# A change to a kernel

A Trainium2 kernel in raw Bass. Each change is traced through the code before it is run; then its result is given, and at the end why.

## The inputs

From the reference program:

~~~python
D_MODEL = 1024
BATCH = 1
SEQ = 1024
DEPTH = 1
CHUNK = 64
RNN_WIDTH = 1024
RNN_HEADS = 8
RNN_HEAD_DIM = RNN_WIDTH // RNN_HEADS
CONV_WIDTH = 4
LRU_C = 8.0
SGU_WIDTH = 1024
SGU_GROUPS = 8
SGU_GROUP_DIM = SGU_WIDTH // SGU_GROUPS
SGU_BLOCK = 2 * CHUNK
D_FF = 3 * D_MODEL
FFN_CONV_WIDTH = 3
N_BRANCHES = 2
N_MOD = 6
EPS = 1e-6
IN_COLS = 2 * RNN_WIDTH + 2 * SGU_WIDTH + N_BRANCHES * D_MODEL
kernel_name = "hybrid_rglru_sgu_convffn_block"
_drawn_inputs = setup_inputs
def setup_inputs(seed: int = 0) -> dict:
    key = jax.random.key(seed)
    ks = jax.random.split(key, 26)
    def nrm(k, shape, scale):
        return jax.random.normal(k, shape, jnp.float32) * scale
    a_c = jax.random.uniform(ks[12], (DEPTH, RNN_WIDTH), jnp.float32, 0.9, 0.999)
    s = a_c ** (1.0 / LRU_C)
    lru_lambda = jnp.log(s) - jnp.log1p(-s)
    return {
        "x": nrm(ks[0], (BATCH, SEQ, D_MODEL), 1.0),
        "c": nrm(ks[1], (BATCH, D_MODEL), 1.0),
        "w_ada": nrm(ks[2], (DEPTH, D_MODEL, N_MOD * D_MODEL), D_MODEL ** -0.5),
        "b_ada": nrm(ks[3], (DEPTH, N_MOD * D_MODEL), 0.02),
        "norm_mix_g": 1.0 + nrm(ks[4], (DEPTH, D_MODEL), 0.05),
        "w_in": nrm(ks[5], (DEPTH, D_MODEL, IN_COLS), D_MODEL ** -0.5),
        "rnn_conv_w": nrm(ks[6], (DEPTH, CONV_WIDTH, RNN_WIDTH), CONV_WIDTH ** -0.5),
        "rnn_conv_b": nrm(ks[7], (DEPTH, RNN_WIDTH), 0.02),
        "lru_w_a": nrm(ks[8], (DEPTH, RNN_HEADS, RNN_HEAD_DIM, RNN_HEAD_DIM), RNN_HEAD_DIM ** -0.5),
        "lru_b_a": nrm(ks[9], (DEPTH, RNN_WIDTH), 0.02),
        "lru_w_x": nrm(ks[10], (DEPTH, RNN_HEADS, RNN_HEAD_DIM, RNN_HEAD_DIM), RNN_HEAD_DIM ** -0.5),
        "lru_b_x": nrm(ks[11], (DEPTH, RNN_WIDTH), 0.02),
        "lru_lambda": lru_lambda,
        "sgu_ln_g": 1.0 + nrm(ks[13], (DEPTH, SGU_WIDTH), 0.05),
        "sgu_ln_b": nrm(ks[14], (DEPTH, SGU_WIDTH), 0.02),
        "sgu_w_s": nrm(ks[15], (DEPTH, SGU_GROUPS, SGU_BLOCK, SGU_BLOCK), SGU_BLOCK ** -0.5),
        "sgu_b_s": 1.0 + nrm(ks[16], (DEPTH, SGU_GROUPS, SGU_BLOCK), 0.1),
        "w_branch_a": nrm(ks[17], (DEPTH, RNN_WIDTH, D_MODEL), RNN_WIDTH ** -0.5),
        "w_branch_b": nrm(ks[18], (DEPTH, SGU_WIDTH, D_MODEL), SGU_WIDTH ** -0.5),
        "w_out": nrm(ks[19], (DEPTH, D_MODEL, D_MODEL), D_MODEL ** -0.5),
        "norm_ffn_g": 1.0 + nrm(ks[20], (DEPTH, D_MODEL), 0.05),
        "w_up": nrm(ks[21], (DEPTH, D_MODEL, 2 * D_FF), D_MODEL ** -0.5),
        "ffn_conv_w": nrm(ks[22], (DEPTH, FFN_CONV_WIDTH, 2 * D_FF), FFN_CONV_WIDTH ** -0.5),
        "ffn_conv_b": nrm(ks[23], (DEPTH, 2 * D_FF), 0.02),
        "w_down": nrm(ks[24], (DEPTH, D_FF, D_MODEL), D_FF ** -0.5),
        "norm_final_g": 1.0 + nrm(ks[25], (D_MODEL,), 0.05),
    }
def setup_inputs(seed=0):
    import zlib
    import numpy as np
    out = dict(_drawn_inputs(seed))
    spreads = {}
    factors = {'lru_b_a': 38.301,
     'lru_b_x': 8.0,
     'sgu_ln_g': 6.996,
     'sgu_ln_b': 28.588,
     'ffn_conv_b': 6.072,
     'rnn_conv_b': 3.577,
     'sgu_b_s': 3.564,
     'norm_ffn_g': 2.725}
    for name, (base, spread) in spreads.items():
        noise = np.random.default_rng([zlib.crc32(name.encode()), seed]).standard_normal(out[name].shape)
        drawn = base * np.exp(spread * noise) if base else spread * noise
        out[name] = __import__('jax').numpy.asarray(drawn.astype(out[name].dtype))
    for name, factor in factors.items():
        out[name] = (out[name] * factor).astype(out[name].dtype)
    return out
~~~

## The kernel

This version passes the check below. Parts that the changes do not touch are left out, as marked.

~~~python
from contextlib import ExitStack
import concourse.bass as bass
from concourse import mybir
F32 = mybir.dt.float32
F32R = mybir.dt.float32r
ALU = mybir.AluOpType
ACT = mybir.ActivationFunctionType
AX = mybir.AxisListType.X
P = 128
HALF = 512
EPS = 1e-6
LRU_C = 8.0
def build(nc, a, out):
    _, S, D = a["x"].shape
    KT = D // P
    NB = S // P
# ... lines 17 to 19 left out
    assert S == 2 * HALF and KT == 8 and G == KT and FT % KT == 0 and a["lru_w_a"].shape[2] == P
# ... lines 21 to 54 left out
    with ExitStack() as ctx:
# ... lines 56 to 59 left out
        TILE = 4 * S
        OFF = {}
        at = BASE
        for name, size in (("H", 8 * 2 * TILE), ("Y", 8 * 2 * TILE), ("X", 8 * TILE),
                           ("WRAW", 2 * TILE), ("WSP", 4 * TILE), ("T", 4 * TILE), ("BD", 3 * KB),
# ... lines 65 to 68 left out
        def place(name, shape, dt, region, offset=0):
            return nc.alloc_sbuf_tensor_at(name, [P] + shape, dt, offset=OFF[region] + offset)
        QUAD = 8 * HALF * 4
        KH = KT // 2
        HALF_OP = KH * P * 4
        def quad(name, region, offset):
            return place(name, [2, KH, HALF], F32R, region, offset)
        yq = place("yq", [4, 2, KH, HALF], F32R, "Y")
        b11, b21, b22, b12 = (yq[:, i, :, :, :] for i in range(4))
        t1q, t2q, t3q = (quad(n, "H", i * QUAD) for i, n in enumerate(("t1q", "t2q", "t3q")))
        t4q = quad("t4q", "Y", 3 * QUAD)
        t1w, t2w, t3w = (place(n, [KH, HALF], F32, "H", i * QUAD + QUAD // 2) for i, n in enumerate(("t1w", "t2w", "t3w")))
        raw = [place(f"raw{i}", [KH, P], F32, r, o) for i, (r, o) in enumerate(
            [("WRAW", i * HALF_OP) for i in range(4)] + [("T", 0), ("T", HALF_OP)])]
        wop = [place(f"wop{i}", [2, KH, P], F32R, "WSP", 2 * i * HALF_OP) for i in range(4)]
        snap_p1 = place("snap_p1", [HALF], F32, "T", 3 * TILE)
        snap_p5 = place("snap_p5", [HALF], F32, "T", 3 * TILE + 4 * HALF)
        snap_u2 = place("snap_u2", [HALF], F32, "BD")
        snap_u2r = place("snap_u2r", [HALF], F32, "T", 2 * TILE)
        xtok = place("xtok", [NB, D], F32, "Y")
        ada_w = [place(f"ada_w{i}", [KT, HALF], F32, r, o * QUAD) for i, (r, o) in enumerate(
            [("H", 0), ("Y", 3), ("H", 1), ("Y", 2)])]
        x0T = place("x0T", [KT, S], F32, "H", 2 * QUAD)
        tn = place("tn", [KT, S], F32, "X")
        sq0 = place("sq0", [S], F32, "T", 1 * TILE)
        prow = place("prow", [4, P], F32, "T", 2 * TILE)
        diag0 = place("diag0", [NB, P], F32, "T", 3 * TILE)
        mod_row = place("mod_row", [HALF], F32, "T", 2 * TILE + 4 * HALF)
        rbc0 = place("rbc0", [S], F32, "T", 1 * TILE)
        part_acc = [place(f"part_acc{i}", [HALF], F32, r, o + i % 2 * 4 * HALF) for i, (r, o) in enumerate(
            [("WSP", 3 * TILE), ("WSP", 3 * TILE), ("T", 3 * TILE), ("T", 3 * TILE)])]
        xc_split = place("xc_split", [2, S], F32R, "X")
        xc = [place(f"xc{i}", [S], F32, "X", (3 - i) * TILE) for i in range(2)]
        gg = [place(f"gg{i}", [S], F32, "X", (4 + i) * TILE) for i in range(2)]
        th, m2 = (place(n, [S], F32, "X", (6 + i) * TILE) for i, n in enumerate(("th", "m2")))
        la_a = place("la_a", [S], F32, "H", 3 * QUAD)
        ti = [place(f"ti{i}", [S], F32, "H", 3 * QUAD + (1 + i) * TILE) for i in range(2)]
        bd_raw = place("bd_raw", [2, P], F32, "BD")
        bd_split = place("bd_split", [2, 2, P], F32R, "BD", 2 * P * 4)
        vv = place("vv", [KT, S], F32, "X")
        tg = [place(f"tg{i}", [S], F32, "T", (1 + i) * TILE) for i in range(2)]
        ws_raw = place("ws_raw", [G, P], F32, "T", 1 * TILE)
        vstage = place("vstage", [G, P], F32, "H", 3 * QUAD)
        sbias = place("sbias", [G, P], F32, "H", 3 * QUAD + TILE)
        vhat = place("vhat", [G, P], F32, "H", 3 * QUAD + 2 * TILE)
        wsT = place("wsT", [G, P], F32, "H", 3 * QUAD + 3 * TILE)
        ya_split = place("ya_split", [KT, 2, S], F32R, "H")
        ya_raw = [place("ya_raw0", [KH, S], F32, "H", 3 * QUAD), place("ya_raw1", [KH, S], F32, "Y")]
        yb_split = [place(f"yb_split{k}", [2, S], F32R, "Y", ((1 + k // 2) % 4) * QUAD + k % 2 * 2 * TILE) for k in range(KT)]
        merged_split = place("merged_split", [KT, 2, S], F32R, "H")
        xT = place("xT", [KT, S], F32, "X")
        mt = place("mt", [S], F32, "T", 3 * TILE)
        ada_ring = [[place("ada_ring0", [D], F32, "X", 6 * TILE), place("ada_ring1", [D], F32, "T", 3 * TILE)],
                    [place(f"ada_ring{2 + i}", [D], F32, "H", 3 * QUAD + i * TILE) for i in range(2)]]
        ada_acc = [place("ada_acc0", [D], F32, "X", 7 * TILE), place("ada_acc1", [D], F32, "H", 3 * QUAD + 2 * TILE)]
        n22, n12 = (place(n, [KH, HALF], F32, "H", (i + 1) * QUAD) for i, n in enumerate(("n22", "n12")))
        HID_AT = [("H", 3 * QUAD), ("H", 3 * QUAD + QUAD // 2), ("T", TILE), ("H", 0)]
        hid = [place(f"hid{i}", [2, S], F32R, r, o) for i, (r, o) in enumerate(HID_AT)]
        hidw = [place(f"hidw{i}", [2, S], F32, r, o) for i, (r, o) in enumerate(HID_AT)]
        part_b = [place(f"part_b{i}", [2, HALF], F32R, r, o) for i, (r, o) in enumerate(HID_AT)]
        part_t = [place(f"part_t{i}", [2, HALF], F32R, r, o) for i, (r, o) in enumerate(HID_AT)]
        raw_t = [place(f"raw_t{i}", [2, HALF], F32, r, o) for i, (r, o) in enumerate(HID_AT)]
        part_3 = [place(f"part_3{i}", [2, HALF], F32R, r, o + TILE) for i, (r, o) in enumerate(HID_AT)]
        DK = 2
        D_SIZE = 2 * DK * HALF * 4
        D_AT = [("Y", 0), ("Y", 1), ("H", 1), ("H", 2), ("H", 3), ("Y", 4), ("Y", 5),
                ("H", 4), ("H", 5), ("Y", 2), ("Y", 3), ("Y", 6), ("Y", 7), ("H", 6)]
        D_FREED = (1, 1, 2, 3, 3, 4, 4, 5, 5, 6, 6, 7, 7)
        dq = [place(f"dq{i}", [2, DK, HALF], F32, r, o * D_SIZE) for i, (r, o) in enumerate(D_AT)]
# ... lines 138 to 144 stand in the diff
        otok = place("otok", [NB, D], F32, "Y", 8 * TILE)
        coff = [0]
        def const(name, shape, dt=F32):
            n = 4
            for d in shape:
                n *= d
            t = place(name, shape, dt, "C", coff[0])
            coff[0] += (n + 31) // 32 * 32
            return t
        pc = const("pc", [4 * P])
        ident = const("ident", [P])
        ones = const("ones", [P])
        mod = const("mod", [6 * KT])
# ... lines 158 to 183 left out
        ps = [ctx.enter_context(nc.psum_tensor(f"ps{i}", [P, 2, HALF], F32)) for i in range(4)]
# ... lines 185 to 197 left out
        tn_ready, norm_hi, norm_lo, spilled = sem("tn_ready"), sem("norm_hi"), sem("norm_lo"), sem("spilled")
# ... lines 199 to 219 left out
        x2_ready, sq2_ready, q2_added = (sem(x) for x in ("x2_ready", "sq2_ready", "q2_added"))
        x2_half, sq2_half, q2_half = sem("x2_half"), sem("sq2_half"), sem("q2_half")
        half_done = sem("half_done")
        ss_ready, ss_root, diag_ready, rbc_ready, nt_ready = (
            sem(x) for x in ("ss_ready", "ss_root", "diag_ready", "rbc_ready", "nt_ready"))
        dsh_ready, t_made = sem("dsh_ready"), sem("t_made")
# ... lines 226 to 228 left out
        part_out = [sem(f"part_{n}_out") for n in ("b", "t", "3")]
        block_landed = [sem(f"block_landed{i}") for i in range(7)]
        tile_done, down_used, fin_ready, sqf_ready, qf_added = (
            sem(x) for x in ("tile_done", "down_used", "fin_ready", "sqf_ready", "qf_added"))
        o_psum, o_act, o_dve, stored = (sem(x) for x in ("o_psum", "o_act", "o_dve", "stored"))
        H = [slice(h * HALF, (h + 1) * HALF) for h in range(2)]
        HB = NB // 2
        SEQ = [("G", 0), ("G", 1)] + [("R", m) for m in range(KT)] + [("ZV", i) for i in range(4)]
        SEQ += [("G", g) for g in range(2, KT)] + [(kind, i) for kind in ("ZU", "A", "B", "O") for i in range(4)]
        NF = len(SEQ)
        SEQ += [("U", u) for u in range(FT)]
        NP = FT // 2 - 2
# ... lines 241 to 247 stand in the diff
        BANKS = [(ps[2], ps[1]), (ps[0], ps[3])]
        V_BLOCK = {AT["G", 2 + b] if b < 6 else AT["ZU", b - 6]: b for b in range(NB)}
        ADA_AT = {AT["A", 1]: 0, AT["A", 2]: 1, AT["B", 0]: 2, AT["B", 1]: 3}
        SUMS_AT = {AT["A", 2]: 0, AT["A", 3]: 1, AT["B", 1]: 2, AT["B", 3]: 3}
        def plain(item):
            return item[0] in "ABOML" or item == ("G", 0) or item[0] == "U" and item[1] < PLAIN
        def left_of(item):
            if item[0] in "ML":
                return [f"D{i}" for i in range(4)]
            if item == ("U", 0):
                return ("A11", "A21", "A12", "A22")
            if item == ("G", 0):
# ... lines 260 to 263 left out
        first_op, n_ops, used_at, slot_of, loads, s_slots, block_unit = {}, 0, {}, [], {}, {}, {}
# ... lines 265 to 267 left out
        for item in SEQ:
            first_op[item] = n_ops
# ... lines 270 to 282 left out
            for i, name in enumerate(names):
                slot_of.append(own[name])
                depth.append(CHUNKS[item[1] // (KT // 2)][1] - CHUNKS[item[1] // (KT // 2)][0] if item[0] == "D" else KH)
                if item[0] in "ML":
                    used_at[n_ops] = (tile_done, (KT if item[0] == "L" else 0) + (KT // 2 if i < 2 else KT))
                else:
                    n_used += 1
                    used_at[n_ops] = (used, n_used)
                if len(names) < 7 or name in ("S3", "A12", "A22"):
                    spare.append((own[name][0], n_ops))
                elif name == "S4":
                    spare += [(own["S2"][0], n_ops), (own["S4"][0], n_ops)]
                n_ops += 1
        NO = first_op["O", 0]
        NU = first_op["U", 0]
# ... lines 298 to 313 left out
        def prev_unit(pos, kind, back=1):
# ... lines 315 to 328 left out
        x_keep = nc.dram_tensor("x_keep", (P, KT, S), F32, kind="Internal").ap()
        ya_keep = nc.dram_tensor("ya_keep", (P, KT, S), F32, kind="Internal").ap()
        hid_keep = nc.dram_tensor("hid_keep", (P, 7, 2, FT // 2, HALF), F32, kind="Internal").ap()
        gate_keep = nc.dram_tensor("gate_keep", (P, 2 * KT, S), F32, kind="Internal").ap()
        block = ctx.enter_context(nc.Block())
        @block.sync
        def _(sp):
# ... lines 336 to 343 left out
            def load_modulation(p):
                c0 = (D if p in SCALE_PARTS else 0) + p // 2 * HALF
                for i, k in enumerate((slice(0, KH), slice(KH, KT))):
                    sp.dma_start(ada_w[p][:, k, :], w_ada[:, k, c0:c0 + HALF]).then_inc(ada_landed[p][i], 16)
            def weights(pos, start=0, stop=4):
                kind, u = item = SEQ[pos]
                for name, slot, freed_by in loads[item][start:stop]:
                    if freed_by is not None:
                        sp.wait_ge(f_lo, freed_by + 1)
                    if kind in "ML":
                        i = int(name[1])
                        src = w_down[:, 2 * NP + (2 if kind == "L" else 0) + i % 2, i // 2 * HALF:(i // 2 + 1) * HALF]
# ... lines 356 to 360 left out
                    else:
                        row, half = int(name[1]) - 1, int(name[2]) - 1
                        w, c0 = {"R": (w_in, row * D + u * P), "ZU": (w_in, 2 * D + (2 * u + row) * P),
                                 "ZV": (w_in, 3 * D + (2 * u + row) * P), "G": (w_in, 4 * D + (2 * (u if u > 1 else name[0] == "B") + row) * P),
                                 "A": (w_pa, (2 * u + row) * P), "B": (w_pb, (2 * u + row) * P),
                                 "O": (w_o, (2 * u + row) * P), "U": (w_up, (u + row * FT) * P)}[kind]
# ... lines 367 to 415 left out
            for pos in range(2, NF):
# ... lines 417 to 419 left out
                if g is not None:
# ... lines 421 to 423 left out
                if g is not None:
# ... lines 425 to 436 left out
                if m is not None and m + 1 < KT:
                    load_block_diag(m + 1)
                m = prev_unit(now, "R", 2)
                if m is not None:
# ... lines 441 to 472 left out
            def block_back(c, i):
# ... lines 474 to 477 left out
                elif n < len(dq):
                    sp.wait_ge(*used_at[first_op["U", FT - 1] + D_FREED[n] - 1])
# ... lines 480 to 485 left out
            for pos in range(NF, len(SEQ)):
                kind, u = SEQ[pos - 1]
                j = u // 2 - 1
                spilling = kind == "U" and 2 <= u < 2 * NP + 2
                weights(pos, 0, 2)
                if (kind, u) == ("U", PLAIN + 1):
# ... lines 492 to 494 left out
                if (kind, u) == ("U", FT - 1):
                    block_back(0, 0)
                weights(pos, 2, 3)
                if (kind, u) == ("U", FT - 1):
# ... lines 499 to 505 left out
                elif spilling:
                    part_to_dram(j, "t1")
                    if u > PLAIN:
                        part_to_dram(j, "t3")
                if kind == "U" and u % 2 and u < 2 * NP:
                    part_to_dram(j + 1, "b11")
                if (kind, u) == ("U", FT - 1):
# ... lines 513 to 523 left out
        def _(pool):
# ... lines 525 to 529 left out
            def weight_sums(item, parts=(0, 1)):
# ... lines 531 to 533 left out
                if 0 in parts:
                    if at["S1"][1] is not None:
# ... lines 536 to 541 left out
                    nc.gpsimd.tensor_tensor(a21, a11, a21, ALU.subtract).then_inc(s_made, 1)
                if 1 in parts:
                    pool.wait_ge(f_lo, n0 + 1)
                    pool.wait_ge(s_made, made + 2)
                    nc.gpsimd.tensor_tensor(a11, s1, a11, ALU.subtract).then_inc(s_made, 1)
# ... lines 547 to 549 left out
                    nc.gpsimd.tensor_tensor(s1, a12, a11, ALU.subtract).then_inc(s_made, 1)
            for pos in range(2, AT["A", 0]):
                weight_sums(SEQ[pos])
                m = prev_unit(pos, "R", 2)
                if m is not None:
# ... lines 555 to 560 left out
            for pos in range(NF + PLAIN, len(SEQ) - 1):
# ... lines 562 to 573 left out
        def _(pe):
            PRODUCTS = ((0, 0), (0, 1), (1, 0))
            def token_sums(psum, h, q=q):
                for j in range(HB):
                    last = nc.tensor.matmul(psum[:, j:j + 1], q[:, h * HALF + j * P:h * HALF + (j + 1) * P],
# ... lines 579 to 634 left out
            keep_busy(1, xtok[:, 0, 0:HALF])
# ... lines 636 to 652 left out
            def set_free(pos, tile):
# ... lines 654 to 658 left out
                if m is not None:
                    pe.wait_ge(gates_read, 2 * m + 1 + tile)
                if b is not None:
# ... lines 662 to 666 left out
                if tile == 0 and e is not None:
# ... lines 668 to 680 left out
            def unit(pos, t_base=None, between=None, chunk=None):
# ... lines 682 to 684 left out
                b11_, t1_, t2_, b22_, t3_, b21_, t4_ = UP_BLOCKS if chunk is None else (dq[(7 * chunk + i) % len(dq)][:, :, :, :].bitcast(F32R) for i in range(7))
                def t_ready(i):
                    if t_base is not None:
                        pe.wait_ge(sum_lo, t_base + i)
                def landed(i):
                    if chunk is not None:
                        pe.wait_ge(block_landed[i], 16 * chunk + 16)
                def aside(w):
                    if between is not None:
# ... lines 694 to 722 left out
            def plain_unit(banks, n0, right, free, k_sem=None):
                for s, psum in enumerate(banks):
                    free(s)
                    for k in range(KT):
# ... lines 727 to 729 left out
                        if k_sem is not None and s == 0:
# ... lines 731 to 779 left out
            def between(pos, w):
                past = BANKS[(pos - 1) % 2]
                m = prev_unit(pos, "R")
                if m is not None and w == 4:
# ... lines 784 to 845 left out
            def proj_half(s, h, middle=None, later=None):
                for k in range(KT):
# ... lines 848 to 850 left out
                    if k == KH and middle is not None:
                        middle()
                    if k == KH + 2 and later is not None:
# ... lines 854 to 868 left out
            def second_sums():
                pe.wait_ge(ss_root, 1)
                pe.wait_ge(q2_added, KT)
                token_sums(ps[3][:, 1, :], 1)
            proj_half(0, 1, first_sums, lambda: norm_scale(0))
            proj_half(1, 1)
            def second_unit(pos):
                pe.wait_ge(norm_lo, 3 * KT)
                pe.wait_ge(x2_ready, KT)
                plain_unit(BANKS[pos % 2], first_op[SEQ[pos]], normed, lambda s: None)
            def first_unit():
                left = (b11, b21)
                pe.wait_ge(x2_half, 2)
                for k in range(KT):
# ... lines 883 to 889 stand in the diff
                        if k % KH == 0:
                            ready(n)
                        three(psum[:, 0, :], wop[n % 4], k % KH, left[k // KH], k % KH, k == 0, k == KT - 1)
                pe.wait_ge(x2_ready, KT)
                turns = [(k, s) for k in range(KH) for s in range(2)]
                turns += [(k, s) for s in range(2) for k in range(KH, KT)]
                right = (b12, b22)
                for k, s in turns:
                    if s == 0:
                        pe.wait_ge(norm_lo, 2 * KT + k + 1)
                    done = three(BANKS[0][s][:, 1, :], wop[(NU + 2 * (k // KH) + s) % 4], k % KH, right[k // KH], k % KH,
                                 k == 0, k == KT - 1)
                    if k in (KH - 1, KT - 1):
# ... lines 903 to 940 left out
            for pos in range(NF + 1, len(SEQ) - 1):
# ... lines 942 to 947 left out
                elif u >= PLAIN:
                    unit(pos, t_base=4 if u == PLAIN else None)
# ... lines 950 to 984 left out
        def _(act):
            epsc = eps_t[:, 0:1]
            def hi(n):
                slot, landed, count = slot_of[n]
                act.wait_ge(landed, count)
                if n >= 4:
                    act.wait_ge(*used_at[n - 4])
                nc.scalar.activation(wop[n % 4][:, 0, 0:depth[n], :], raw[slot][:, 0:depth[n], :], ACT.Copy).then_inc(f_hi, 1)
# ... lines 993 to 1038 left out
            def norm_high(k):
                act.wait_ge(tn_ready, k + 1)
                nc.scalar.activation(yq[:, 0:4:3, 0, k, :] if k < KH else yq[:, 1:3, 0, k - KH, :],
                                     tn[:, k, :].rearrange("p (h t) -> p h t", t=HALF), ACT.Identity,
                                     bias=mod[:, k:k + 1]).then_inc(norm_hi, 1)
            u_of = ((t1q, t1w[:, :, :], 1), (t2q, t2w[:, :, :], 2), (t3q, tn[:, 0:KH, H[1]], 4), (t4q, tn[:, KH:KT, H[0]], 3))
# ... lines 1045 to 1061 left out
            hi(0)
            row_copy(1)
            hi(1)
            act.wait_ge(shift_ready, 1)
            norm_high(0)
            hi(2)
            for k in range(1, KH):
                norm_high(k)
            for n in range(3, 7):
                hi(n)
# ... lines 1072 to 1074 left out
            hi(7)
# ... lines 1076 to 1201 left out
            hi(8)
            hi(9)
            gate_tanh(0, 1)
            u_high(3)
            hi(10)
            gate_tanh(1, 0)
            for pos in range(2, AT["A", 0]):
                kind, u = SEQ[pos]
                n0 = first_op[kind, u]
                m, m_past = prev_unit(pos, "R"), prev_unit(pos, "R", 2)
                b = V_BLOCK[pos] if pos in V_BLOCK else None
                for w in range(7):
# ... lines 1214 to 1220 stand in the diff
                            block_diag_high(m)
                        elif pos > 2:
                            OUT[SEQ[pos - 1][0]](pos - 1, 1)
                        if SEQ[pos] == ("G", 2):
                            stage(0)
                    if w == 1 and m is not None:
                        gate_gelu(pos - 1)
                    if w == 2:
                        if pos == 2:
                            u_high(2)
                        if b is not None:
                            deviation(b)
# ... lines 1233 to 1235 left out
                    if w == 3:
                        if pos == 2:
                            gate_tanh(1, 1)
                        if b is not None and b + 1 < NB:
                            stage(b + 1)
                        if SEQ[pos] == ("ZU", 3):
                            ya_high(2)
                            ya_high(3)
                        if SEQ[pos] == ("ZV", 1):
                            act.wait_ge(ws_psum, 1)
                            nc.scalar.activation(wsT[:, :, :], blocks(BANKS[(pos - 1) % 2][0]), ACT.Copy).then_inc(ws_ready, 1)
                    if w == 5:
                        if SEQ[pos] == ("ZU", 3):
                            ya_high(4)
# ... lines 1250 to 1256 stand in the diff
                    if m is not None and w == 4:
                        gate_pair(m, BANKS[(pos - 1) % 2])
                        decay(m, hi, n0 + 8)
                    if m is not None and w == 6:
                        hi(n0 + 9)
                    if w == 6 and kind != "R":
                        OUT[kind](pos, 0)
            def merged_high(k):
                act.wait_ge(mb_done, k + 1)
                if k >= 6:
                    act.wait_ge(mod_ready, 4)
                nc.scalar.activation(merged_split[:, k, 0, :], xT[:, k, :], ACT.Copy).then_inc(mg_hi, 1)
            for pos in range(AT["A", 0], NF - 4):
                kind, i = SEQ[pos]
                n0 = first_op[kind, i]
                for w in range(4):
# ... lines 1273 to 1284 left out
                    hi(n0 + w + 3)
            merged_high(7)
            hi(NO + 3)
            def proj(m):
                act.wait_ge(x2_ready, m + 1)
                if m:
                    act.wait_ge(q2_added, m)
                nc.scalar.activation(sq[:, :], xT[:, m, :], ACT.Square).then_inc(sq2_ready, 1)
                hi(NO + 2 * m + 4)
                hi(NO + 2 * m + 5)
# ... lines 1295 to 1307 left out
            square(KT - 2, 0, q2_added, KT - 2, sq2_half)
# ... lines 1309 to 1311 left out
            def norm_high(n):
                h, k = divmod(n, KT)
                act.wait_ge(nt_ready, n + 1)
                scaled, piece = ((n11, n21), (n12, n22))[h][k // KH][:, k % KH, :], ((b11, b21), (b12, b22))[h][k // KH]
# ... lines 1316 to 1320 left out
            square(KT - 2, 1, q2_added, KT - 2, sq2_ready)
            hi(NU)
            hi(NU + 1)
            norm_high(2)
            act.wait_ge(x2_ready, KT)
            square(KT - 1, 1, q2_added, KT - 1, sq2_ready)
            norm_high(3)
            hi(NU + 2)
            hi(NU + 3)
# ... lines 1330 to 1333 left out
            def tap(u, s, pos):
                n0, slot = first_op["U", u], hid_slot(u)
                if u < PLAIN:
# ... lines 1337 to 1382 left out
            def t_high(i):
                dst, src = ((t1q, t1w), (t2q, t2w), (t3q, t3w), (t4q, n21))[i]
                act.wait_ge(t_made, KH * (i + 1))
                if i == 1:
                    act.wait_ge(t_made, 3 * KH)
                if i == 3:
                    act.wait_ge(*used_at[first_op["U", 1] + 3])
                nc.scalar.activation(dst[:, 0, :, :], src[:, :, :], ACT.Copy).then_inc(sum_hi, 1)
            hi(NU + 4)
            t_high(0)
            hi(NU + 5)
            tap(0, 0, NF)
            hi(NU + 6)
            tap(0, 1, NF)
            t_high(1)
            hi(NU + 7)
            gelu(0)
            t_high(2)
            hi(NU + 8)
            hi(NU + 9)
            part_high(0, "b11")
            hi(NU + 10)
            tap(1, 0, NF + 1)
            for pos in range(NF + PLAIN, len(SEQ) - 1):
# ... lines 1407 to 1409 left out
                if kind == "M":
                    tap(FT - 1, 1, pos - 1)
                    gelu(FT - 1)
                    hi(n0 + 3)
                    hid_high(FT - 1)
                    for n in range(n0 + 4, n0 + 7):
                        hi(n)
                    continue
                for w in range(7):
                    if w in (1, 2, 3):
                        snap(pos, w - 1)
                    if kind == "U":
                        if w == 0:
                            tap(u - 1, 1, pos - 1)
                        if w == 1 and u == PLAIN:
                            t_high(3)
                        if w == 1:
                            gelu(u - 1)
                        if u >= 2 * NP + 1:
                            if w == 5:
                                hid_high(u - 1)
                            if u == 2 * NP + 1 and w in (0, 3, 6):
                                part_high(j, {0: "b21", 3: "t4", 6: "b22"}[w])
                        elif u == PLAIN:
                            if w == 2:
                                part_high(j, "t1")
                        elif u % 2:
# ... lines 1437 to 1443 stand in the diff
                                part_high(j, "t4")
                            if w == 5:
                                part_high(j, "b22")
                            if w == 6:
                                part_high(j + 1, "b11")
                        elif w in (2, 5, 6):
                            part_high(j, {2: "t1", 5: "t2", 6: "t3"}[w])
                    if n0 + w + 3 < n_ops:
                        hi(n0 + w + 3)
                    if w == 6 and kind == "U":
                        tap(u, 0, pos)
                        if u == PLAIN:
                            part_high(j, "t2")
            hi(n_ops - 1)
# ... lines 1458 to 1487 left out
        def _(dve):
# ... lines 1489 to 1496 left out
            def lo(n):
                dve.wait_ge(f_hi, n + 1)
                kd = depth[n]
                V.tensor_tensor(wop[n % 4][:, 1, 0:kd, :], raw[slot_of[n][0]][:, 0:kd, :], wop[n % 4][:, 0, 0:kd, :].bitcast(F32),
                                ALU.subtract).then_inc(f_lo, 1)
# ... lines 1502 to 1581 left out
            def norm_low(k):
                dve.wait_ge(norm_hi, k + 1)
                low = yq[:, 0:4:3, :, k, :] if k < KH else yq[:, 1:3, :, k - KH, :]
                V.scalar_tensor_tensor(low[:, :, 1, :], tn[:, k, :].rearrange("p (h t) -> p h t", t=HALF), mod[:, k:k + 1],
                                       low[:, :, 0, :].bitcast(F32), ALU.add, ALU.subtract).then_inc(norm_lo, 1)
            def u_sum(dst, x, y):
                V.tensor_tensor(dst, x, y, ALU.subtract).then_inc(u_made, 1)
            u_of = ((t1q, t1w[:, :, :]), (t2q, t2w[:, :, :]), (t3q, tn[:, 0:KH, H[1]]), (t4q, tn[:, KH:KT, H[0]]))
            def u_low(i):
# ... lines 1591 to 1595 left out
                if i in (0, 3):
                    V.tensor_tensor(dst[:, 1, :, :], src, dst[:, 0, :, :].bitcast(F32), ALU.subtract).then_inc(sum_lo, 1)
                else:
                    for k in range(KH):
                        bias = mod[:, KH + k:KH + k + 1] if i == 1 else dsh1[:, k:k + 1]
                        dve.wait_ge(sum_hi, (KH + 1) * (i - 1) + k + 2)
                        last = V.scalar_tensor_tensor(dst[:, 1, k, :], src[:, k, :], bias, dst[:, 0, k, :].bitcast(F32),
                                                      ALU.add, ALU.subtract)
# ... lines 1604 to 1609 left out
            lo(0)
            normed(1)
            mod_columns(1).then_inc(shift_ready, 1)
            lo(1)
            norm_low(0)
            lo(2)
# ... lines 1616 to 1620 left out
            lo(3)
            mod_pieces(2, range(KT))
            mod_pieces(3, range(2))
            lo(4)
# ... lines 1625 to 1627 left out
            lo(5)
            mod_columns(3).then_inc(shift_ready, 1)
            dve.wait_ge(shift_ready, 2)
            V.tensor_tensor(dsh1[:, :], mod[:, KH:KT], mod[:, 0:KH], ALU.subtract).then_inc(dsh_ready, 1)
            lo(6)
# ... lines 1633 to 1635 left out
            lo(7)
# ... lines 1637 to 1641 left out
            u_sum(t1w[:, :, :], tn[:, 0:KH, H[1]], tn[:, 0:KH, H[0]])
            dve.wait_ge(u_made, 1)
            u_sum(t2w[:, :, :], tn[:, KH:KT, H[1]], t1w[:, :, :])
# ... lines 1645 to 1648 left out
            lo(8)
            lo(9)
            u_low(1)
            u_sum(tn[:, 0:KH, H[1]], tn[:, KH:KT, H[1]], tn[:, 0:KH, H[1]])
            lo(10)
            def conv(m, banks):
                x, src = xc[m % 2], flat(banks[0])
                dve.wait_ge(tap0, m + 1)
                for d in range(1, CW):
                    tap = V.scalar_tensor_tensor(x[:, d:S], src[:, 0:S - d], C("rnn_conv_w", (CW - 1 - d) * KT + m), x[:, d:S],
# ... lines 1659 to 1662 left out
            def block_diag_low(m):
                dve.wait_ge(bd_hi, m + 1)
                V.tensor_tensor(bd_split[:, 1, :, :], bd_raw[:, :, :], bd_split[:, 0, :, :].bitcast(F32),
                                ALU.subtract).then_inc(bd_lo, 1)
            def conv_low(m):
                dve.wait_ge(xc_hi, m + 1)
                V.tensor_tensor(xc_split[:, 1, :], xc[m % 2][:, :], xc_split[:, 0, :].bitcast(F32), ALU.subtract)\
# ... lines 1670 to 1689 left out
            def v_norm(b, bank):
                dve.wait_ge(sd_ready, b + 1)
                step(V.reciprocal(rsd[:, :], sd[:, :]))
                V.tensor_scalar(vhat[:, :, :], blocks(bank), mv[:, 0:1], rsd[:, 0:1], ALU.subtract, ALU.mult)\
# ... lines 1694 to 1710 left out
            def ya_low(k):
                dve.wait_ge(ya_hi, k + 1)
                V.tensor_tensor(ya_split[:, k, 1, :], ya_raw[k // KH][:, k % KH, :], ya_split[:, k, 0, :].bitcast(F32),
                                ALU.subtract).then_inc(ya_lo, 1)
            def yb_low(k):
                dve.wait_ge(yb_hi, k + 1)
                V.tensor_tensor(yb_split[k][:, 1, :], vv[:, k, :], yb_split[k][:, 0, :].bitcast(F32), ALU.subtract)\
                 .then_inc(yb_lo, 1)
            for pos in range(2, AT["A", 0]):
# ... lines 1720 to 1724 left out
                for w in range(7):
                    if w >= 4:
                        join(pos, w - 4)
                    if m is not None and w == 5:
                        gated_input(m)
                    if m is not None:
# ... lines 1731 to 1735 left out
                    if m_past is not None and w == 1:
                        decay_square(m_past)
                    if m_past is not None and w == 3:
                        scan_input(m_past)
                        scan(m_past)
                    if b is not None:
# ... lines 1742 to 1762 left out
                    lo(n0 + w + 3)
# ... lines 1764 to 1798 left out
            def merged_low(k):
                dve.wait_ge(mg_hi, k + 1)
                V.tensor_tensor(merged_split[:, k, 1, :], xT[:, k, :], merged_split[:, k, 0, :].bitcast(F32),
                                ALU.subtract).then_inc(mg_lo, 1)
            for pos in range(AT["A", 0], NF - 4):
# ... lines 1804 to 1806 left out
                for w in range(4):
# ... lines 1808 to 1815 left out
                    lo(n0 + w + 3)
# ... lines 1817 to 1821 left out
                    if pos in ADA_AT:
                        e = ADA_AT[pos]
                        late = 2 if e == 3 else 4
                        for k in range(late * (w - 2), late * (w - 1)) if e % 2 and w >= 2 else range(2 * w, 2 * w + 2) if e % 2 == 0 else ():
# ... lines 1826 to 1838 left out
            lo(NO + 3)
# ... lines 1840 to 1845 left out
            def rms_diag(h):
                dve.wait_ge(ss_root, 1 + h)
                step(inverse_root(h))
                V.tensor_tensor(diag[:, HB * h:HB * h + HB, :], ident[:, :].unsqueeze(1).to_broadcast([P, HB, P]),
                                rs[:, HB * h:HB * h + HB].unsqueeze(2).to_broadcast([P, HB, P]), ALU.mult)\
                 .then_inc(diag_ready, 1)
# ... lines 1852 to 1855 left out
            def add_square(m):
                dve.wait_ge(sq2_ready, m + 1)
                if m == 0:
                    V.tensor_copy(q[:, :], sq[:, :]).then_inc(q2_added, 1)
                else:
                    dve.wait_ge(q2_added, m)
                    V.tensor_tensor(q[:, :], q[:, :], sq[:, :], ALU.add).then_inc(q2_added, 1)
            def proj(m):
# ... lines 1864 to 1868 left out
                lo(NO + 2 * m + 4)
                lo(NO + 2 * m + 5)
# ... lines 1871 to 1881 left out
            add_square_half(0, sq2_half, 1, q2_added, KT - 2, q2_half)
# ... lines 1883 to 1885 left out
            rms_diag(0)
            V.tensor_tensor(dsh[:, :], mod[:, 3 * KT + KH:4 * KT], mod[:, 3 * KT:3 * KT + KH], ALU.subtract).then_inc(dsh_ready, 1)
            def scaled_of(n):
                h, k = divmod(n, KT)
                return ((n11, n21), (n12, n22))[h][k // KH][:, k % KH, :]
            def h2_scaled(n):
                h, k = divmod(n, KT)
                if k == 0:
                    dve.wait_ge(rbc_ready, h + 1)
                V.scalar_tensor_tensor(scaled_of(n), xT[:, k, H[h]], s2[:, k:k + 1], ps[3][:, h, :],
                                       ALU.mult, ALU.mult).then_inc(nt_ready, 1)
            def h2_lo(n):
# ... lines 1898 to 1900 left out
                V.scalar_tensor_tensor(piece[:, 1, k % KH, :], scaled_of(n),
                                       mod[:, 3 * KT + k:3 * KT + k + 1], piece[:, 0, k % KH, :].bitcast(F32),
                                       ALU.add, ALU.subtract).then_inc(norm_lo, 1)
            h2_scaled(0)
            h2_scaled(1)
            proj_half(0, 1)
            h2_lo(0)
            add_square_half(1, sq2_ready, KT - 1, q2_added, KT - 2, q2_added)
            lo(NU)
            lo(NU + 1)
            h2_lo(1)
            h2_scaled(2)
            proj_half(1, 1)
            h2_scaled(3)
            h2_lo(2)
            add_square_half(1, sq2_ready, KT, q2_added, KT - 1, q2_added)
            h2_lo(3)
            h2_scaled(4)
            lo(NU + 2)
# ... lines 1920 to 1942 stand in the diff
                dst, src = hidw[hid_slot(u)][:, 1 - s, :], flat(BANKS[pos % 2][s])
                f, k = u + s * FT, FW - 1 - d
                if d == 1:
                    dve.wait_ge(tap0ab, 2 * u + s + 1)
                else:
                    dve.wait_ge(vch, conv_at[u, s])
                tap = V.scalar_tensor_tensor(dst[:, d:S], src[:, 0:S - d],
                                             C("ffn_conv_w01" if k < 2 else "ffn_conv_w2", k % 2 * 2 * FT + f), dst[:, d:S],
                                             ALU.mult, ALU.add)
                if d == 1:
                    conv_at[u, s] = step_number(tap)
                else:
                    tap.then_inc(taps_done, 1)
# ... lines 1956 to 1960 left out
            def hid_low(u):
                slot = hid_slot(u)
                dve.wait_ge(hid_hi, u - 2 * NP + 1)
                V.tensor_tensor(hid[slot][:, 1, :], hidw[slot][:, 1, :], hid[slot][:, 0, :].bitcast(F32),
                                ALU.subtract).then_inc(hid_lo, 1)
            def part_sum(j, part):
# ... lines 1967 to 1982 left out
                V.tensor_tensor(dst, x, y, ALU.subtract).then_inc(part_raw, 1)
            def part_low(j, part):
# ... lines 1985 to 1993 left out
                V.tensor_tensor(dst[:, 1, :], src, dst[:, 0, :].bitcast(F32), ALU.subtract).then_inc(part_lo, 1)
# ... lines 1995 to 1998 left out
                    dve.wait_ge(*used_at[first_op[SEQ[pos]] + 6])
                dve.wait_ge(joined, 3 * block_unit[SEQ[pos]] + (2 if s else 3))
                V.scalar_tensor_tensor(xT[:, m, :], flat(BANKS[pos % 2][s]), mod[:, 5 * KT + m:5 * KT + m + 1],
                                       xT[:, m, :], ALU.mult, ALU.add).then_inc(down_used, 1)
            def middle_evict(m, pos):
                dve.wait_ge(tile_done, m + 1)
                V.scalar_tensor_tensor(xT[:, m, :], flat(BANKS[pos % 2][m % 2]), mod[:, 5 * KT + m:5 * KT + m + 1],
                                       xT[:, m, :], ALU.mult, ALU.add).then_inc(down_used, 1)
            def t_low(i):
                dst, src = ((t1q, t1w), (t2q, t2w), (t3q, t3w), (t4q, n21))[i]
                dve.wait_ge(sum_hi, 3 + 2 * KH + i)
                if i == 1:
# ... lines 2011 to 2017 stand in the diff
            lo(NU + 5)
            dve.wait_ge(dsh_ready, 2)
            for k in range(KH):
                V.scalar_tensor_tensor(t3w[:, k, :], n22[:, k, :], dsh[:, k:k + 1], n12[:, k, :],
                                       ALU.add, ALU.subtract).then_inc(t_made, 1)
            conv_tap(0, 0, 1, 0)
            conv_tap(0, 0, 2, 0)
            lo(NU + 6)
            t_low(0)
            conv_tap(0, 1, 1, 0)
            conv_tap(0, 1, 2, 0)
            lo(NU + 7)
            dve.wait_ge(t_made, 2 * KH)
            for k in range(KH):
                V.scalar_tensor_tensor(n21[:, k, :], n21[:, k, :], mod[:, 3 * KT + KH + k:3 * KT + KH + k + 1],
                                       t2w[:, k, :], ALU.add, ALU.subtract).then_inc(t_made, 1)
            t_low(1)
            lo(NU + 8)
            gate_mul(0)
            lo(NU + 9)
            t_low(2)
            part_low(0, "b11")
            lo(NU + 10)
            for pos in range(NF + PLAIN, len(SEQ) - 1):
# ... lines 2042 to 2044 left out
                if kind == "M":
                    conv_tap(FT - 1, 0, 1, pos - 1)
                    conv_tap(FT - 1, 0, 2, pos - 1)
                    lo(n0 + 3)
# ... lines 2049 to 2055 left out
                    lo(n0 + 4)
                    hid_low(FT - 1)
                    middle_evict(4, pos)
                    lo(n0 + 5)
                    for m in range(5, KT):
                        middle_evict(m, pos)
                    lo(n0 + 6)
                    continue
                for w in range(7):
                    if w >= 4:
                        join(pos, w - 4)
                    if w == 0:
                        if kind == "D" and u:
                            evict(pos - 1, 1)
                        if (kind, u) == ("U", PLAIN):
                            lo(n0 + 3)
                    if kind == "U":
# ... lines 2073 to 2075 left out
                        if w == 2 and u == PLAIN:
                            t_low(3)
                        if w in (1, 2):
                            conv_tap(u - 1, 1, w, pos - 1)
                        if w == 3:
                            gate_mul(u - 1)
                        if u >= 2 * NP + 1 and w == 6:
                            hid_low(u - 1)
                        if u % 2 and u <= 2 * NP + 1:
                            if u == PLAIN + 1 and w == 0:
                                part_sum(j, "t3")
                            if u == PLAIN + 1 and w == 1:
                                part_low(j, "t3")
                            if w == (2 if u == PLAIN + 1 else 0):
                                part_low(j, "b21")
# ... lines 2091 to 2097 stand in the diff
                            if w == 6 and u < 2 * NP:
                                part_low(j + 1, "b11")
                        elif u % 2 == 0 and u <= 2 * NP:
                            if w == 1:
                                part_sum(j, "t1")
                            if w == (5 if u == PLAIN else 4):
                                part_sum(j, "t2")
                                part_low(j, "t1")
                            if w == 5 and u > PLAIN:
# ... lines 2107 to 2116 stand in the diff
            evict(len(SEQ) - 2, 1)
            lo(n_ops - 1)
            LB, OB = BANKS[(len(SEQ) - 1) % 2], BANKS[len(SEQ) % 2]
            quarter = [LB[0][:, 0, :], LB[0][:, 1, :], LB[1][:, 0, :], LB[1][:, 1, :]]
            def last_evict(i):
                h, m = divmod(i, KT)
                dve.wait_ge(tile_done, KT + i + 1)
                V.scalar_tensor_tensor(xT[:, m, H[h]], quarter[i % 4], mod[:, 5 * KT + m:5 * KT + m + 1],
                                       xT[:, m, H[h]], ALU.mult, ALU.add).then_inc(down_used, 1)
            def out_half(i):
                dve.wait_ge(o_psum, i + 1)
                V.tensor_scalar(otok[:, i, H[1]], OB[i % 2][:, 1, :], rs[:, i:i + 1], None, ALU.mult).then_inc(o_dve, 1)
            for i in range(KT + 5):
# ... lines 2130 to 2159 left out
~~~

## The check

Each version is built for the chip and then run in the instruction-level simulator with its race detector on. The run must end, and the outputs must be finite and agree with the reference within bounds. A version can fail by a data race, a semaphore race, a deadlock, NaN or inf, wrong values, a read of memory that it has not written, or a refusal by the build. The simulator fills memory that was never written with NaN and refuses most reads of bytes that still belong to an earlier tile.

## Change 1, to the kernel above

~~~diff
--- before.py
+++ after.py
@@ -138,7 +138,8 @@
         q = place("q", [S], F32, "T", 3 * TILE)
         sq = place("sq", [S], F32, "Y", 3 * QUAD)
         diag = place("diag", [NB, P], F32, "Y", 3 * QUAD + TILE)
-        n11, n21 = place("n11", [KH, HALF], F32, "Y", 3 * QUAD + 2 * TILE), place("n21", [KH, HALF], F32, "T", TILE)
+        n11_rows, n21 = place("n11_rows", [KH, S], F32, "H", 3 * QUAD), place("n21", [KH, HALF], F32, "T", TILE)
+        n11 = n11_rows[:, :, 0:HALF]
         qf = place("qf", [S], F32, "H", QUAD)
         sqf = [place(f"sqf{i}", [HALF], F32, "H", QUAD + TILE + i * 4 * HALF) for i in range(4)]
         fin = place("fin", [KT, S], F32, "Y")
@@ -241,7 +242,6 @@
         CHUNKS = [(c, c + DK) for c in range(0, NP, DK)]
         SEQ += [("M", 0)] + [("D", (KT // 2) * c + i) for c in range(len(CHUNKS)) for i in range(KT // 2)] + [("L", 0)]
         PLAIN = 2
-        LATE = (PLAIN + 1, PLAIN + 3)
         ND = KT + KT * len(CHUNKS)
         assert CHUNKS[-1][1] == NP
         AT = {item: pos for pos, item in enumerate(SEQ)}
@@ -883,7 +883,7 @@
                     pe.wait_ge(norm_lo, KT + k + 1)
                     if k == KH - 1:
                         second_sums()
-                    if k == KH + 2:
+                    if k == KH + 1:
                         norm_scale(1)
                     for s, psum in enumerate(BANKS[0]):
                         n = NU + 2 * (k // KH) + s
@@ -1214,7 +1214,6 @@
                     if w in (1, 2, 3):
                         snap(pos, w - 1)
                     if m is not None and w == 2:
-                        hi(n0 + 4)
                         conv_high(m)
                     if w == 0:
                         if m is not None:
@@ -1250,7 +1249,7 @@
                             ya_high(5)
                     if w == 6 and kind == "R":
                         conv_start(pos)
-                    if m is None or w < 5 and w != 1:
+                    if m is None or w < 5:
                         hi(n0 + w + 3)
                     if m_past is not None and w == 2:
                         decay_root(m_past)
@@ -1437,7 +1436,7 @@
                             if u == PLAIN + 1 and w == 1:
                                 part_high(j, "t3")
                             b21_at = 2 if u == PLAIN + 1 else 0
-                            t4_at = 5 if u in LATE else 3
+                            t4_at = 5 if u == PLAIN + 1 else 3
                             if w == b21_at:
                                 part_high(j, "b21")
                             if w == t4_at:
@@ -1920,23 +1919,26 @@
             lo(NU + 3)
             h2_lo(4)
             h2_scaled(5)
+            dve.wait_ge(q2_added, KT)
+            rms_diag(1)
             h2_lo(5)
             h2_scaled(6)
-            dve.wait_ge(q2_added, KT)
-            rms_diag(1)
+            h2_scaled(7)
             h2_lo(6)
-            h2_scaled(7)
+            h2_scaled(KT)
             h2_lo(7)
-            for k in range(2):
-                h2_scaled(KT + k)
+            h2_scaled(KT + 1)
             for k in range(KT):
-                if k < KH:
-                    dve.wait_ge(nt_ready, KT + k + 1)
-                    V.tensor_tensor(t1w[:, k, :], n12[:, k, :], n11[:, k, :], ALU.subtract).then_inc(t_made, 1)
-                    dve.wait_ge(t_made, k + 1)
                 h2_lo(KT + k)
                 if k + 2 < KT:
                     h2_scaled(KT + k + 2)
+            def left_difference(k):
+                dve.wait_ge(nt_ready, KT + k + 1)
+                V.tensor_tensor(t1w[:, k, :], n12[:, k, :], n11[:, k, :], ALU.subtract).then_inc(t_made, 1)
+            left_difference(0)
+            lo(NU + 4)
+            for k in range(1, KH):
+                left_difference(k)
             dve.wait_ge(x2_ready, KT)
             conv_at = {}
             def conv_tap(u, s, d, pos):
@@ -2011,7 +2013,7 @@
                     dve.wait_ge(t_made, 4 * KH)
                 V.tensor_tensor(dst[:, 1, :, :], src[:, :, :], dst[:, 0, :, :].bitcast(F32), ALU.subtract).then_inc(sum_lo, 1)
             dve.wait_ge(norm_lo, 3 * KT)
-            lo(NU + 4)
+            dve.wait_ge(t_made, KH)
             for k in range(KH):
                 V.scalar_tensor_tensor(t2w[:, k, :], n22[:, k, :], mod[:, 3 * KT + KH + k:3 * KT + KH + k + 1],
                                        t1w[:, k, :], ALU.add, ALU.subtract).then_inc(t_made, 1)
@@ -2091,7 +2093,7 @@
                             if w == 2:
                                 part_sum(j, "t4")
                                 part_low(j, "t2")
-                            if w == (5 if u in LATE else 4):
+                            if w == (5 if u == PLAIN + 1 else 4):
                                 part_low(j, "t4")
                             if w == 5 and u < 2 * NP or w == 6 and u > 2 * NP:
                                 part_low(j, "b22")
@@ -2107,10 +2109,7 @@
                                 part_sum(j, "t3")
                             if w == 6 and u > PLAIN:
                                 part_low(j, "t3")
-                    late = kind == "U" and u in LATE
-                    if late and w == 5:
-                        lo(n0 + 7)
-                    if n0 + w + 3 < n_ops and (w or (kind, u) != ("U", PLAIN)) and not (late and w == 4):
+                    if n0 + w + 3 < n_ops and (w or (kind, u) != ("U", PLAIN)):
                         lo(n0 + w + 3)
                     if w == 6 and kind == "D":
                         evict(pos, 0)
~~~

### Trace

1. Hunks in order.
 - `n11` moves from Y at `3*QUAD + 2*TILE` to `n11_rows[:, :, 0:HALF]` in H at `3*QUAD`.
 - `LATE` goes; it named u = 3 and 5.
 - PE `first_unit`: `norm_scale(1)` at k = 5 instead of 6.
 - ACT, R-following units: `hi(n0 + 4)` moves from w = 2 to the general line at w = 1.
 - ACT: `t4_at` for u = 5 goes from 5 to 3.
 - DVE: `rms_diag(1)` moves before `h2_lo(5)`; `h2_scaled(7)`, `(8)` and `(9)` come earlier; the `t1w` differences follow the `h2_lo` loop; `lo(NU + 4)` comes after the first difference.
 - DVE: `dve.wait_ge(t_made, KH)` stands where `lo(NU + 4)` was.
 - DVE: `part_low` of t4 for u = 5 goes from w = 5 to 4; the late `lo(n0 + 7)` handling goes.

2. Bytes of `n11`. TILE = 4096 and QUAD = 16384. H has 65536 bytes, so `n11_rows` of [4, 1024] F32 fills 49152 to 65536 and fits exactly. Row k uses 2048 bytes from 49152 + 4096k. `n11[:, k % KH, :]` slices an AP again, as the code does with `b11` from `yq`, and the step along the partition stays an element step.

3. Who else has those bytes? `merged_split` [8, 2, 1024] at H 0 gives index k 8192 bytes, so 49152 is k = 6. Rows 0 to 3 of `n11` fall on (6, hi), (6, lo), (7, hi), (7, lo), each in token columns 0 to 511. Does `h2_scaled(0)` overwrite an operand the projection still needs? It stands before `proj_half(0, 1)`, so PE still has second-half work. It first does `dve.wait_ge(rbc_ready, h + 1)`, and that broadcast depends on the first-half row sums, hence on all eight first-half projection tiles. The remaining calls have h = 1, columns 512 to 1023, which the 4096-byte row pitch leaves alone. The body of `proj_half` is left out, but its argument h and the split x2_half and x2_ready counts fit this reading.

4. Next tenants at H 49152: `hid0` and `hid1`, 8192 bytes each. ACT's `tap(0, 0, NF)` may write one. Before it ACT runs `t_high(0)`, with `act.wait_ge(t_made, KH * (i + 1))`, that is 4. Those four increments are the four differences, the last readers of `n11` on DVE. ACT's own `norm_high` reads precede as well: DVE's `h2_lo` waits on `norm_hi` for them ahead of the differences. The DVE `h2_lo` reads of `n11` precede the differences on DVE's FIFO queue. `dq[13]` at ("H", 6) comes far later.

5. Why were differences interleaved before? Old `n11` lay at Y 3*QUAD + 8192. `b12` is yq index 3, also at Y 3*QUAD, and its low part for k lies at + 8192 + 2048k: exactly old `n11` row k. Hence the removed `dve.wait_ge(t_made, k + 1)` ahead of `h2_lo(KT + k)`. With `n11` in H that overlap is gone, so deferral leaves its data intact.

6. The differences now. `left_difference(0)` waits nt_ready 9, the last waits 12; all 16 scalings are already issued. `n12` is at H 32768 to 40960 and `t1w` at 8192 to 16384. Does anything clobber `n12` first? `t_high(2)` writes t3q's high part there, but needs t_made 12. `t_high(1)` writes over `n22` after t_made 12 too. Writing `t1w` follows rbc_ready 2, which needs the second-half projections, so `merged_split` is finished with. The next read, `t2w` from `t1w`, is preceded by `dve.wait_ge(t_made, KH)`. Counts stay 4, 8, 12, 16.

7. `lo(NU + 4)` after one difference: it waits f_hi NU + 5. ACT's `hi(NU + 4)` precedes `t_high(0)`, so it needs no t_made. It needs op NU used by PE; PE's right-side turns with k up to 3 need norm_lo 2*KT + 4 = 20, and all 24 low parts are already issued. No loop closes.

8. `rms_diag(1)` earlier. It waits ss_root 2, fed by PE's `second_sums()` at k = 3, which has needed norm_lo 12, given by `h2_lo(3)`. q2_added KT is issued before `h2_lo(3)`. The printed DVE order now has nt_ready 6 issued at that point, formerly 7. Would ACT reach its second root without `norm_high(6)`? ACT lines 1330 to 1333 are left out; if the root stood after `norm_high(6)`, DVE and ACT would wait on each other. Nothing printed puts it there, so this is an open risk, not a finding.

9. PE at k = 5 first passes `pe.wait_ge(norm_lo, KT + k + 1)`, 14, met by `h2_lo(5)`; `rms_diag(1)` is already behind that on DVE. So `norm_scale(1)` runs and yields rbc_ready 2. DVE needs it in `h2_scaled(KT)`, after `h2_lo(6)`: PE does not need anything later than `h2_lo(5)` to deliver it. The wop operands at k = 4 need `lo(NU + 2)` and `lo(NU + 3)`, both earlier.

10. PSUM in that stretch: the scale goes to `ps[3][:, 1, :]`, while `h2_scaled(6)` and `(7)` read `ps[3][:, 0, :]`. Each half is 512 fp32, one 2 KiB bank, and the Trainium skill's PSUM page says different banks do not collide. `diag` (Y 3*QUAD + 4096) is overwritten by `b12` high rows 2 and 3 only in `norm_high(KT + 2)` and later, whose nt_ready follows rbc_ready 2.

11. `hi(n0 + 4)` for R. Old issue: w = 0 gives +3, w = 2 gives +4 and +5, then +6, +7. New: w = 0 to 4 gives +3 to +7, each once; +8 stays in `decay`, +9 at w = 6. The move crosses `snap(pos, 1)` only. It waits for op n0's use, the first product, whose operands precede it. DVE's `lo(n0 + 4)` at w = 1 is met sooner.

12. u = 5 (PLAIN + 3). DVE `part_sum` t4 at w = 2, ACT `part_high` at w = 3, DVE `part_low` at w = 4: this is the sequence u = 7 onward runs. For u = 3, t4 stays at ACT w = 5 and DVE w = 5. The general line now issues `lo(n0 + 7)` at w = 4 for both; ACT's `hi(n0 + 7)` at w = 4 follows `hi(n0 + 6)` and precedes ACT's u = 3 t4 work. Every n from n0 + 3 to n0 + 9 appears once. The slot reuse waits inside `part_high` are left out.

13. Weighing. The riskiest new access is the `n11` write over `merged_split` while second-half projections run; the wait on rbc_ready and the pitch of S close it. The later reuse is closed by t_made in `t_high(0)`. The unseen place of ACT's second root is the residual hang risk. No printed line breaks, so a pass is forecast.

Verdict before the run: it passes the check (chance of passing: 80 in 100).

### Result

The version passed the check. It also gave the right result on a Trainium2 chip.

## Why change 1 passed

A near version failed with a data race:

~~~text
RaceCondition: Single-core race (core 0)
READ(t1w_54) without proper synchronization with prior op WRITE(t1w_54) which is DVE instruction #672, but this READ is only synchronized with DVE instructions through #671.
Prior Instruction I-15252 : DVE TensorTensor wait:S[nt_ready]>=9 out=[dt.float32@t1w_54_set:[[2048, 128], [1, 512]]] in=[dt.float32@n12_128_set:[[2048, 128], [1, 512]], dt.float32@n11_rows_170_set:[[4096, 128], [1, 512]]] op=AluOpType.subtract  update:S[t_made]++1
[cut]
~~~

From that version to this one (the hunks that bear on the fault; 6 others are left out):

~~~diff
--- before.py
+++ after.py
@@ -2016,4 +2014,5 @@
                 V.tensor_tensor(dst[:, 1, :, :], src[:, :, :], dst[:, 0, :, :].bitcast(F32), ALU.subtract).then_inc(sum_lo, 1)
             dve.wait_ge(norm_lo, 3 * KT)
+            dve.wait_ge(t_made, KH)
             for k in range(KH):
                 V.scalar_tensor_tensor(t2w[:, k, :], n22[:, k, :], mod[:, 3 * KT + KH + k:3 * KT + KH + k + 1],
~~~

The place most easily broken is DVE reading its own `t1w`. The old code took each difference before `h2_lo(KT + k)` and followed it with `dve.wait_ge(t_made, k + 1)`, so all four were waited for in the loop. The change moves the differences behind the last `h2_lo` and drops those waits.

Every `norm_lo` increment then comes before them. `dve.wait_ge(norm_lo, 3 * KT)`, that is 24, proves the low parts finished but says nothing of `t1w`; `lo(NU + 4)` waits on `f_hi`. The new `dve.wait_ge(t_made, KH)` supplies 4, one count per difference, before the `t2w` loop reads `t1w`.

The near version has the moved differences without that wait. Its message names the prior write as #672, waiting `nt_ready` 9 and incrementing `t_made`: `left_difference(0)`. Synchronization only through #671 fits the last `h2_lo`, directly ahead of it. The reader is cut; likely it is the first `t2w` instruction, since `t_high(0)` on ACT waits `t_made` 4.

The Trainium skill's VectorE page says the DRAIN after a DVE op does not make a same-engine read-after-write safe, though one intervening DVE op removes the stale read that it measured; here, with DVE ops in between, the simulator's race detector still reported the pair, since nothing the reader had waited for covers #672. The passing version also ran right on the chip; no chip run of the near version is shown.

The trace in hindsight. Step 6 decided it: it checks that the `t2w` read of `t1w` "is preceded by `dve.wait_ge(t_made, KH)`", the line the near version lacks. Step 13 ranked the `n11` write over `merged_split` as riskier, while the near version failed at `t1w`.

Step 1 is false in one detail: `h2_scaled(9)` does not come earlier. It stood after `h2_lo(7)` and `h2_scaled(8)` and still does, with the same instructions before it; only `h2_scaled(7)` and `h2_scaled(8)` move up. Nothing later rests on this.

Step 3 rested partly on the left-out body of `proj_half`, step 8 on ACT lines left out around the second root, and step 12 on the waits inside `part_high`. The pass settles step 8's doubt: DVE and ACT do not block each other with 6 rather than 7 `nt_ready` counts issued before `rms_diag(1)`. It also shows no race in the simulator from the `n11` placement.

To carry over. When a VectorE producer moves behind the instructions whose semaphore its VectorE consumer waits on, and its own wait is removed, check that a wait on the producer's own increment or on that of a later VectorE compute instruction (VectorE's own wait, or that of another engine whose later increment VectorE waits on, as `h2_lo` does with `norm_hi`), or an explicit drain, still stands between it and the first read. An earlier count on the same queue does not cover it.
